# A change to a kernel

A Trainium2 kernel in Tile. Each change is traced through the code before it is run; then its result is given, and at the end why.

## The inputs

From the reference program:

~~~python
D_MODEL = 2048
BATCH = 1
SEQ = 512
DEPTH = 1
CHUNK = 64
Q_BLOCK = 128
HEAD_DIM = 128
N_HEADS = 4
BRANCH_W = N_HEADS * HEAD_DIM
N_BRANCH = 3
LEFT_CHUNKS = 8
BAND = (LEFT_CHUNKS + 1) * CHUNK
MAX_REL = 128
N_REL = 2 * MAX_REL + 1
QKVG_COLS = N_BRANCH * 4 * BRANCH_W
IN_COLS = QKVG_COLS + N_HEADS + N_BRANCH * D_MODEL
EPS = 1e-6
NEG = -1e30
kernel_name = "hybrid_fox_chunkrel_stickbreak_gated"
_drawn_inputs = setup_inputs
def setup_inputs(seed: int = 0) -> dict:
    key = jax.random.key(seed)
    ks = jax.random.split(key, 10)
    f32 = jnp.float32
    x = jax.random.normal(ks[0], (BATCH, SEQ, D_MODEL), f32)
    norm_g = 1.0 + 0.02 * jax.random.normal(ks[1], (DEPTH, D_MODEL), f32)
    w_in = jax.random.normal(ks[2], (DEPTH, D_MODEL, IN_COLS), f32) * D_MODEL ** -0.5
    b_f = 3.0 + 0.1 * jax.random.normal(ks[3], (DEPTH, N_HEADS), f32)
    b_gate = 0.02 * jax.random.normal(ks[4], (DEPTH, N_BRANCH * D_MODEL), f32)
    qk_norm_g = 1.0 + 0.02 * jax.random.normal(ks[5], (DEPTH, 4, HEAD_DIM), f32)
    rel_bias = 0.5 * jax.random.normal(ks[6], (DEPTH, N_HEADS, N_REL), f32)
    w_up = jax.random.normal(ks[7], (DEPTH, N_BRANCH, BRANCH_W, D_MODEL), f32) * BRANCH_W ** -0.5
    w_out = jax.random.normal(ks[8], (DEPTH, D_MODEL, D_MODEL), f32) * D_MODEL ** -0.5
    return {"x": x, "norm_g": norm_g, "w_in": w_in, "b_f": b_f, "b_gate": b_gate,
            "qk_norm_g": qk_norm_g, "rel_bias": rel_bias, "w_up": w_up, "w_out": w_out}
def setup_inputs(seed=0):
    import zlib
    import numpy as np
    out = dict(_drawn_inputs(seed))
    spreads = {}
    factors = {'norm_g': 7.098, 'b_f': 22.229, 'b_gate': 8.0, 'qk_norm_g': 8.0, 'rel_bias': 3.167}
    for name, (base, spread) in spreads.items():
        noise = np.random.default_rng([zlib.crc32(name.encode()), seed]).standard_normal(out[name].shape)
        drawn = base * np.exp(spread * noise) if base else spread * noise
        out[name] = __import__('jax').numpy.asarray(drawn.astype(out[name].dtype))
    for name, factor in factors.items():
        out[name] = (out[name] * factor).astype(out[name].dtype)
    return out
~~~

## The kernel

This version passes the check below. Parts that the changes do not touch are left out, as marked.

~~~python
import math
from contextlib import ExitStack
import concourse.bass as bass
import concourse.tile as tile
from concourse import mybir
from concourse._compat import with_exitstack
F32 = mybir.dt.float32
F32R = mybir.dt.float32r
BF16 = mybir.dt.bfloat16
AF = mybir.ActivationFunctionType
ALU = mybir.AluOpType
AX = mybir.AxisListType
P = 128
HP = P // 2
S = 512
D = 2048
HD = 128
NH = 4
W = 512
NB = 3
KT = D // P
QB = S // P
DT = D // P
UK = 8
NQ = 4
HS = S // 2
# ... lines 27 to 29 left out
LA = 2
A, B, C = 0, 1, 2
Q, K, V, G = 0, 1, 2, 3
PE, ACT, DVE = 0, 1, 2
MARGIN = 0.25
class Event:
    def __init__(self, t=None):
        self.t = t
class Slots:
    def __init__(self, n, kept=0):
        self.free, self.kept = [0.0] * n, kept
class Task:
    def __init__(self, gen, slack, ready):
        self.gen, self.slack, self.ready = gen, slack, ready
        self.prev, self.fin = None, 0.0
        self.engine = self.cost = self.due = self.wait = None
class Flow:
    LATE = (0.3, 0.12, 0.12)
    def __init__(self):
        self.clock = [0.0] * 3
        self.idle = [0.0] * 3
        self.now = self.fin = 0.0
        self.tasks = []
    def set(self, event):
        event.t = self.fin
    def give(self, slots, n=1):
        slots.free += [self.fin] * n
    def spawn(self, gen, slack, ready=None):
        task = Task(gen, slack, self.now if ready is None else ready)
        self.tasks.append(task)
        self.advance(task)
    def advance(self, task):
        while True:
            self.ready = task.ready
            w = task.wait
# ... lines 65 to 70 left out
            task.wait = w
# ... lines 72 to 93 left out
            task.wait = None
    def run(self):
        while self.tasks:
# ... lines 97 to 105 left out
            assert best is not None, [
                (t.gen.__qualname__.split(".")[-1], t.gen.gi_frame.f_lineno,
                 (len(t.wait[0].free), t.wait[1]) if isinstance(t.wait, tuple) else "event") for t in self.tasks]
# ... lines 109 to 118 left out
def mm_us(n, x=1):
    return x * max(0.115, n / 2400 + 0.0133)
def act_us(n, x=1):
    return x * (0.075 + 0.00095 * n)
def dve_us(n, x=1):
    return x * (0.1 + 0.00105 * n)
@with_exitstack
def hybrid_kernel(
    ctx: ExitStack,
    tc: tile.TileContext,
    xT: bass.AP,
    xn: bass.AP,
    begin: bass.AP,
# ... lines 132 to 137 stand in the diff
    w_out: bass.AP,
    out: bass.AP,
):
    nc = tc.nc
    PS = bass.MemoryType.PSUM
    cp = ctx.enter_context(tc.tile_pool(name="cp", bufs=1))
    xp = ctx.enter_context(tc.tile_pool(name="xp", bufs=NX))
    wp = ctx.enter_context(tc.tile_pool(name="wp", bufs=3))
    tp = ctx.enter_context(tc.tile_pool(name="tp", bufs=NT))
    sp = ctx.enter_context(tc.tile_pool(name="sp", bufs=8))
    dp = ctx.enter_context(tc.tile_pool(name="dp", bufs=1, space=bass.MemoryType.DRAM))
    pa = ctx.enter_context(tc.tile_pool(name="pa", bufs=4, space=PS))
    pt = ctx.enter_context(tc.tile_pool(name="pt", bufs=4, space=PS))
    uid = [0]
    def nm(s):
        uid[0] += 1
        return f"{s}_{uid[0]}"
    flow = Flow()
    spawn, set_, give = flow.spawn, flow.set, flow.give
    t2s, atts, raws, xps = Slots(NT, KEPT), Slots(4), Slots(NR), Slots(NX)
    accs = [Slots(2), Slots(1), Slots(1)]
    def t2(s, dt=F32):
        return tp.tile([P, S], dt, tag="t2", name=nm(s))
    def small(s):
        return sp.tile([P, 1], F32, tag="small", name=nm(s))
    def acc(i=0):
        return pa.tile([P, S], F32, tag=f"acc{i}", name=nm("acc"), bufs=1 if i else 2)
    def att():
        return pt.tile([P, S], F32, tag="att", name=nm("att"))
    def f(ap):
        return ap.bitcast(F32)
    def blk(i):
        return slice(i * P, (i + 1) * P)
    LH, RH = slice(0, HS), slice(HS, S)
    def two(ap):
        return ap.rearrange("p (h s) -> p h s", h=2)
    class Parts:
        def __init__(self, s, ev=None):
            self.t = xp.tile([P, 2, 2, HS], F32R, tag="x", name=nm(s))
            self.hi, self.lo = self.t[:, :, 0, :], self.t[:, :, 1, :]
            self.ev = ev or [Event(), Event()]
# ... lines 179 to 182 left out
    def pair_of(name, dt=F32R):
        return t2(name + "h", dt), t2(name + "l", dt)
    def split(hi, lo, src, n, ev=None, due=(), hi_ev=None):
        yield (ACT, act_us(n), *due)
        nc.scalar.activation(hi, src, AF.Copy)
        if hi_ev is not None:
            set_(hi_ev)
        yield (DVE, dve_us(n), *due)
        nc.vector.tensor_sub(lo, src, f(hi))
        if ev is not None:
            set_(ev)
    def minus(to, a, b):
        nc.vector.scalar_tensor_tensor(to, a, -1.0, b, op0=ALU.mult, op1=ALU.subtract)
    def mm3(ps, lh, ll, rh, rl, start, stop, more=False):
        nc.tensor.matmul(ps, lh, rh, start=start, stop=False, skip_group_check=more)
        nc.tensor.matmul(ps, lh, rl, start=False, stop=False, skip_group_check=more)
        nc.tensor.matmul(ps, ll, rh, start=False, stop=stop, skip_group_check=more)
    def mm(ps, w, x, start=False, stop=False, more=False):
        nc.tensor.matmul(ps, w, x, start=start, stop=stop, skip_group_check=more)
    line = [0.0, 0.0]
    def landing(ready, kb):
        line[0] = max(line[0], ready) + 0.5
        line[1] = max(line[1], line[0] + 1.0) + kb / (340.0 if line[1] < 60.0 else 370.0)
        return line[1] + 1.5
    def fetch(to, src, ready, kb, queue=nc.sync):
        i = queue.dma_start(to, src)
        if len(first) < N_FIRST and queue is nc.sync:
            first.append(tc.keep_in_program_order(i))
        return Event(landing(ready, kb))
    def add_up(to, src, ready, kb):
        nc.gpsimd.dma_start(to, src, accum_op=ALU.add)
        line[1] = max(line[1], ready + 1.0) + kb / 170.0
        return Event(line[1] + 2.5)
# ... lines 216 to 236 left out
    identf = cp.tile([P, P], F32, name="identf")
# ... lines 238 to 251 left out
    nc.vector.tensor_copy(w2[:, KT * NH:], zerof[:, :32])
    def small_parts():
        yield DVE, 0.8
        nc.vector.tensor_copy(w2[:, :KT * NH].rearrange("p (k h) -> p k h", k=KT), wf)
# ... lines 256 to 258 left out
    t2s.free.pop()
    ctx.enter_context(tc.manual_schedule(engines={mybir.EngineType.PE, mybir.EngineType.Activation,
                                                  mybir.EngineType.DVE}))
    units = []
    side = {}
    cur = [0]
    def at(u, g, slack=5.0):
        side.setdefault(u, []).append((g, slack))
    class Unit:
# ... lines 268 to 274 stand in the diff
            return self.raw
        def split_done(self):
            give(raws)
# ... lines 278 to 284 stand in the diff
        for s in u.srcs:
            yield raws, 1
            t = raw_tile(u.shape)
# ... lines 288 to 296 stand in the diff
                yield ACT, act_us(n // 2)
                nc.scalar.activation(u.hi[:, 2 * h:2 * h + 2, :], u.source()[:, 2 * h:2 * h + 2, :], AF.Copy)
                if h == 0:
                    set_(u.ready_hi)
# ... lines 301 to 306 stand in the diff
    raw_hi = [Event() for _ in range(KT)]
    raw_ev = [Event() for _ in range(KT)]
    gained = [Event() for _ in range(KT)]
    used_q = [Event() for _ in range(KT)]
    used_f = [Event() for _ in range(NQ)]
    x1 = [Parts("x1", [raw_ev[k], Event()]) for k in range(UK)]
    x2 = [Parts("x2", [raw_ev[k + UK]] * 2) for k in range(UK)]
    xs = x1 + x2
    t23 = [None] * UK
    t4 = [None] * (UK // 2)
    xraw, x_in = [None] * KT, [Event() for _ in range(KT)]
    first_ps = att()
    atts.free.pop()
    del xps.free[UK:]
# ... lines 321 to 324 left out
    def prep_x(kt):
        due = (2.5 + 2.7 * place[kt],)
        yield x_in[kt]
        x, g, h, lo = xraw[kt], gn[:, kt:kt + 1], xs[kt].hi, xs[kt].lo
# ... lines 329 to 336 left out
        nc.vector.scalar_tensor_tensor(lo, two(x), g, f(h), op0=ALU.mult, op1=ALU.subtract)
# ... lines 338 to 346 left out
    def rsqrt(y, ps, n, tmp, size, done=None):
        t, w, v = tmp
        yield ACT, act_us(size)
        nc.scalar.activation(t, ps, AF.Ln, bias=epsc, scale=1.0 / n)
        yield ACT, act_us(size)
        nc.scalar.activation(v, ps, AF.Identity, bias=nhepsc, scale=-0.5 / n)
# ... lines 353 to 355 left out
        nc.scalar.activation(t, t, AF.Exp, scale=-0.5)
# ... lines 357 to 362 left out
    rstd, rstd_ev, begin_free = [x_begin], Event(), Event()
    small_n = cp.tile([P, 6, QB], F32, name="small_n")
    rcol, rcol_s = small_n[:, 0, :], small_n[:, 1, :]
# ... lines 366 to 388 left out
        ps = att()
        yield PE, 0.9
        nc.tensor.matmul(ps, onef, dg, start=True, stop=True)
# ... lines 392 to 397 left out
    def by_norm(c, src=None):
        yield rstd_ev
        yield DVE, dve_us(S)
        nc.vector.tensor_mul(c, c if src is None else src, rstd[0][:c.shape[0], :])
    def combos(k):
        due = (DUE[0] + 0.5 * k,)
        late = (DUE[1] + 0.5 * k,)
# ... lines 405 to 418 left out
        h, lo, ev = x1[k].half(1)
# ... lines 420 to 422 left out
        h, lo, ev = t23[k].half(0)
        yield from split(h, lo, b[:, RH], HS, ev, late)
        h, lo, ev = t23[k].half(1)
# ... lines 426 to 430 left out
        if k % 2 == 0:
            t4[k // 2] = Parts("t4")
            set_(t4_ev[k // 2])
        yield t4_ev[k // 2]
        h, lo, ev = t4[k // 2].half(k % 2)
        yield from split(h, lo, b[:, LH], HS, ev, late)
        give(t2s)
    t4_ev = [Event() for _ in range(UK // 2)]
    def strassen_ops(x1, x2, t23, t4):
        def part(ts, i):
            return lambda k: ts[k] and ts[k].both(i)
        return {1: part(x1, 0), 2: part(x2, 0), 3: part(x2, 1), 5: part(x1, 1), 6: part(t23, 0), 7: part(t23, 1),
                4: lambda k: t4[k // 2] and t4[k // 2].both(k % 2)}
    def halves(c):
        return [w_col[c, 0], w_col[c, 1]]
    class Pair(Unit):
        def __init__(self, task, i):
# ... lines 448 to 454 stand in the diff
            return self.task.there[self.p]
        def source(self):
            return self.task.w[self.p]
        def split_done(self):
            if self.p in (3, 4, 7):
                give(raws)
    class PairTask:
        def __init__(self, src1, src2, ops, c1_done=None, c2r_done=None, c2_done=None, late=False, rest=None,
                     x1_first=False, plain_end=False):
            self.plain_end = plain_end
            self.src, self.ops, self.late, self.rest = (*src1, *src2), ops, late, rest
            self.done = {"c1": c1_done, "c2r": c2r_done, "c2": c2_done}
            self.order = (1, 5, 2, 3, 6, 7, 4) if late else (1, 2, 6, 5, 7, 3, 4)
            if x1_first:
                self.order = (1, 5, 6, 2, 7, 3, 4)
# ... lines 470 to 475 stand in the diff
        def load(self):
            a11, a12, a21, a22 = self.src
            for p, srcs in ((5, (a21, a22)), (1, (a11,)), (2, (a12,)), (7, (a11, a21)), (4, (a22,))):
                yield raws, 1
                t = self.w[p] = raw_tile()
                ev = fetch(t, srcs[0], flow.ready, 512)
                if len(srcs) > 1:
                    ev = add_up(t, srcs[1], ev.t, 512)
                self.there[p].t = ev.t
            self.w[6], self.w[3] = self.w[1], self.w[2]
        def sums(self):
            w, there = self.w, self.there
            n = dve_us(UK * P)
            yield there[5]
            yield self.unit(1).ready
            yield DVE, n
            nc.vector.tensor_add(w[1], w[1], w[5])
            set_(there[6])
            spawn(self.free(5), 1.0)
            yield there[2]
            yield self.unit(2).ready
            yield DVE, n
            nc.vector.tensor_add(w[2], w[2], w[1])
            set_(there[3])
            spawn(self.free(6), 1.0)
        def free(self, p):
            yield self.unit(p).ready
            give(raws)
# ... lines 504 to 510 stand in the diff
                more = onto is not None
                if more:
                    yield self.ev[onto]
                    self.ps[p] = self.ps[onto]
                else:
                    yield accs[bank], 1
                    self.ps[p] = acc(bank)
                def high(first):
                    for j in range(UK):
                        yield lambda: self.ops[p](j) is not None
                        r, _, ev = self.ops[p](j)
                        yield ev
                        start, stop = first and j == 0 and not more, not first and j == UK - 1
                        if single:
                            yield PE, mm_us(HS)
                            mm(self.ps[p][:, LH], u.hi[:, j, :], r[:, 0, :], start, stop, more)
                            yield PE, mm_us(HS)
                            mm(self.ps[p][:, LH], u.hi[:, j, :], r[:, 1, :], more=more)
                        else:
                            yield PE, mm_us(S)
                            mm(two(self.ps[p]), u.hi[:, j, :], r, start, stop, more)
                def low(first):
                    yield u.ready
                    for j in range(UK):
                        yield lambda: self.ops[p](j) is not None
                        _, x, ev = self.ops[p](j)
                        yield ev
                        yield PE, mm_us(HS)
                        mm(self.ps[p][:, LH], u.lo[:, j, :], x, first and j == 0 and not more,
                           not first and j == UK - 1, more)
                steps = (low, high) if u.low_first else (high, low)
                for first, step in zip((True, False), steps):
                    yield from step(first)
            return go
        def after_of(self, i):
# ... lines 546 to 561 left out
            def late():
                ps, bank = self.ps[p][:, LH], accs[self.bank[p]]
# ... lines 564 to 595 left out
                if p == 6:
                    yield ev[3]
                    yield h
                    add(self.c1[:, RH], self.c1[:, RH], self.u[:, LH])
                    finished("c1", self.c1)
                elif p == 7:
                    yield ev[3]
                    yield h
                    minus(self.c2[:, RH], self.c2[:, RH], self.u[:, RH])
                    finished("c2r", self.c2[:, RH])
                elif p == 4:
                    give(t2s)
                    finished("c2", self.c2)
            def go():
                if i == 0 and self.rest is not None:
                    spawn(self.rest(self), 1.0)
# ... lines 612 to 618 stand in the diff
                    nc.scalar.activation(self.u, ps, AF.Copy)
                elif p == 5:
                    yield from new("v")
                    yield a
                    nc.scalar.activation(self.v, ps, AF.Copy)
                elif p == 2:
# ... lines 625 to 627 left out
                    give(bank)
                    yield from new("c1")
                    yield from fold(self.c1[:, LH], self.u)
                    if self.order[1] == 5:
                        give(t2s)
                elif p == 6:
# ... lines 634 to 663 left out
                else:
                    yield lambda: hasattr(self, "c2")
                    c = self.c2[:, LH]
                    if self.plain_end:
                        yield self.c2_ev
                        yield h
                        nc.vector.tensor_sub(c, c, ps[:, LH])
                    else:
                        yield ACT, act_us(HS)
                        nc.scalar.activation(c, ps[:, RH], AF.Copy, scale=-1.0)
                        yield h
                        nc.vector.tensor_sub(c, c, ps[:, LH])
                    give(bank)
                    finished("c2", self.c2)
# ... lines 678 to 685 stand in the diff
        T = S // 32
        lf = cp.tile([P, 4 * T], F32, name="lf")
        parts = cp.tile([P, NQ, T], F32, name="lf_parts")
        v, u, s, p = (lf[:, i * T:(i + 1) * T] for i in range(4))
        yield f_ev
        nc.sync.dma_start(parts, fd.rearrange("(n h) (c t) -> n (h c) t", h=NH, t=T).rearrange("n c t -> c n t"))
        yield Event(f_ev.t + 6.0)
# ... lines 693 to 697 left out
        nc.vector.scalar_tensor_tensor(u, v, -1.0, v, op0=ALU.mult, op1=ALU.min)
# ... lines 699 to 719 left out
    class Head:
        def __init__(self, n, h, last=False):
            self.n, self.h, self.last = n, h, last
            self.prev = heads[-1] if heads else None
            heads.append(self)
            self.hl = [None] * QB
            self.c, self.ev, self.count = {}, {}, {}
        def event(self, *key):
            return self.ev.setdefault(key, Event())
# ... lines 729 to 731 left out
        def got(self, r):
            def go(c):
                self.c[r] = c
                set_(self.event(r))
                return
                yield
            return go
# ... lines 739 to 780 left out
        def parts_of(self, j):
            if j < 3:
                yield t2s, 2
                h, lo = pair_of("a")
# ... lines 785 to 811 left out
        def soft_scores(self, i):
# ... lines 813 to 830 left out
            nc.vector.tensor_tensor_reduce(out=p, in0=ps, in1=self.bias[:, :m] if n == A else self.bias[:, S - m:],
                                           scale=1.0, scalar=-3e38, op0=ALU.add, op1=ALU.max, accum_out=mx)
# ... lines 833 to 866 left out
        def stick_scores(self, i):
# ... lines 868 to 885 left out
            t, r = t2("lk")[:, :m], t2("lr")[:, :m]
            yield ACT, act_us(m)
            nc.scalar.activation(t, z, AF.Abs)
            yield ACT, act_us(m)
            nc.scalar.activation(t, t, AF.Exp, scale=-1.0)
            yield ACT, act_us(m)
            nc.scalar.activation(t, t, AF.Ln, bias=1.0)
            yield ACT, act_us(m)
            nc.scalar.activation(r, z, AF.Relu)
            yield DVE, 0.12 + 0.0022 * m
            nc.vector.tensor_tensor_scan(t[:, ::-1], t[:, ::-1], r[:, ::-1], 0.0, op0=ALU.add, op1=ALU.add)
            give(t2s)
            yield DVE, dve_us(m)
            nc.vector.tensor_sub(z, z, t)
            give(t2s)
# ... lines 901 to 932 stand in the diff
            yield a
            nc.scalar.activation(y, g, AF.Abs)
            yield a
            nc.scalar.activation(y, y, AF.Exp, scale=-1.0)
            yield a
            nc.scalar.activation(y, y, AF.Ln, bias=1.0)
            yield v
            nc.vector.scalar_tensor_tensor(y, g, 0.0, y, op0=ALU.min, op1=ALU.subtract)
# ... lines 941 to 945 left out
            set_(self.event("g"))
        def av(self):
# ... lines 948 to 963 left out
            give(atts)
            set_(self.event("y"))
            if not self.last:
                yd[self.n, self.h] = dp.tile([P, S], F32, name=nm("yd"))
                nc.sync.dma_start(yd[self.n, self.h], self.y)
                stored(t2s, 1, 256)
        def stages(self):
            s, t = (OFF["s1"], OFF["t1"]) if self.last else (OFF["s"], OFF["t"])
            v, o = (OFF["v1"], OFF["av1"]) if self.last else (OFF["v"], OFF["av"])
            one = lambda fn, i: lambda: fn(i)
            if self.n == C:
                g = [(0, one(self.plain, K)), (0, one(self.plain, Q)), (OFF["cs"] - 2, self.stick_start)]
                g += [(OFF["cs"] + i, one(self.stick_scores, i)) for i in range(QB)]
                g += [(OFF["ct"] + i, one(self.soft_trans, i)) for i in range(QB)]
            else:
# ... lines 979 to 985 stand in the diff
        return halves(NB * 4 * NH + n * DT + d)
    ops = strassen_ops(x1, x2, t23, t4)
    gates = [(n, d) for n in range(NB) for d in range(0, DT, 2)]
    def spill(n, d, c):
        gl[n, d] = dp.tile([P, S], F32, name=nm("gl"))
        nc.sync.dma_start(gl[n, d], c)
        stored(t2s, 1, 256)
    def gate_units(late=False, x1_first=False):
        n, d = gates.pop(0)
        def keep(i):
            def go(c):
                yield from by_norm(c)
                spill(n, d + i, c)
# ... lines 999 to 1005 stand in the diff
                if i == 0:
                    for r in (Q, K, V, G):
                        yield pools[r], 1
                        ps[r] = att() if r in (V, G) else acc(1 + r)
                kts = range(*spans[i])
                per = len(kts)
                for part in range(3):
                    if part == 2:
                        yield u.ready
                    for j, kt in enumerate(kts):
                        yield (raw_hi[kt], raw_ev[kt], raw_ev[kt])[part]
                        yield PE, mm_us(S, 4)
                        x = xs[kt].lo if part == 1 else xs[kt].hi
                        for r in (Q, K, V, G):
                            w = u.lo if part == 2 else u.hi
                            mm(two(ps[r]), w[:, r * per + j, :], x, kt + part == 0, kt + part == KT + 1)
                        if part == 2:
                            set_(used_q[kt])
            return go
        def take(r):
            yield t2s, 1
            c = t2("c")
            if r in (Q, V):
                yield ACT, act_us(S)
                nc.scalar.activation(c, ps[r], AF.Copy)
            else:
# ... lines 1032 to 1037 stand in the diff
            def go():
                kts = [2 * i + j + h for h in (0, UK) for j in range(2)]
                for kt in kts:
                    yield gained[kt]
                yield Event(flow.ready + 2.0)
                yield PE, 1.1
                for j, kt in enumerate(kts):
                    nc.tensor.matmul(first_ps[32 * j:32 * j + 32, :], w2[:, NH * kt:NH * kt + 32], xraw[kt],
                                     start=i == 0, stop=i == NQ - 1, skip_group_check=True, tile_position=(0, 32 * j))
                set_(used_f[i])
                if i == NQ - 1:
                    spawn(take_f(), 1.0, flow.fin)
            return go
        def take_f():
            yield rstd_ev
# ... lines 1053 to 1055 left out
            give(atts)
            for j in range(NQ):
                nc.sync.dma_start(fd[NH * j:NH * (j + 1), :], v[32 * j:32 * j + NH, :])
            stored(t2s, 1, 64)
            f_ev.t = flow.fin + 4.0
        for i in range(NQ):
            at(len(units) + i + 2, logits(i))
        def after():
            for r in (Q, K, V, G):
                spawn(take(r), 1.0, flow.fin)
            return
            yield
        srcs = [w_one[i] for i in range(N_ONE)] + [w_two[i] for i in range(len(SPANS) - N_ONE)]
        return [Unit(mms(i), after if sp[1] == KT else None, shape=(4 * (sp[1] - sp[0]), P), srcs=[srcs[i]])
                for i, sp in enumerate(spans)]
# ... lines 1071 to 1098 stand in the diff
    def freed(slots, n, event=None):
        def go():
            slots.free += [flow.fin] * n
            if event is not None:
                set_(event)
            return
            yield
        return go
    for u, n in ((end - 4, UK), (end - 1, UK), (end, UK), (end + 1, UK // 2)):
        at(u, freed(xps, n))
    def split_y(i):
        def go():
            n, h = (C, B, A)[i // NH], i % NH
            if (n, h) == (A, NH - 1):
                yield last_head.event("y")
                t = last_head.y
            else:
                yield t2s, 1
                t = t2("yr")
                yield fetch(t, yd[n, h], flow.now, 256)
            yield xps, 1
            ys[i] = Parts("y", [y_ev[i]] * 2)
            yield from split(ys[i].hi, ys[i].lo, two(t), S, y_ev[i])
            give(t2s)
# ... lines 1123 to 1126 left out
    def gates_of(d):
        evs = []
# ... lines 1129 to 1133 left out
        for n, ev in zip((C, B, A), evs):
# ... lines 1135 to 1139 left out
    def up_units(d):
        pss, m, evs = [None] * NB, [None], [Event() for _ in range(NB)]
        def mms(i):
            def go(u):
                ks = range(6 * i, 6 * i + 6)
# ... lines 1145 to 1195 left out
    def merged_b(k, b):
# ... lines 1197 to 1202 left out
        ev = Event()
# ... lines 1204 to 1213 left out
        parts, ev = t2("m4", F32R), Event()
# ... lines 1215 to 1217 left out
        ready = up_half if k < 6 else up_done
# ... lines 1219 to 1221 left out
        ev = Event()
# ... lines 1223 to 1233 left out
    def out_pair(e):
        evs = [Event(), Event()]
# ... lines 1236 to 1263 left out
        late = e == 0
        src = [[w_out[e + i, 0], w_out[e + i, 1]] for i in range(2)]
# ... lines 1266 to 1269 left out
    def loads():
# ... lines 1271 to 1283 left out
        for i, sp in enumerate(spans):
# ... lines 1285 to 1290 left out
            if i >= N_FROM:
                for _ in range(N_PER):
# ... lines 1293 to 1296 left out
        for u in units[len(spans):]:
            yield from load_unit(u)
    def stream():
        ends_low = False
        for i, u in enumerate(units):
            cur[0] = i
            for g, slack in side.pop(i, ()):
                spawn(g(), slack, flow.fin)
            for j in range(LA + 1) if i == 0 else (i + LA,):
# ... lines 1306 to 1314 stand in the diff
            yield from u.mms(u)
            if u.after is not None:
                spawn(u.after(), 0.0, flow.fin)
    warm = onef.bitcast(BF16)
    for _ in range(WARM):
        nc.tensor.matmul(first_ps[:, :2 * P], warm[:, :P], warm, start=True, stop=True)
    line[:] = 0.8, 1.9
    flow.fin = 3.5
    spawn(loads(), 0.0, 0.0)
    for kt in range(KT):
        spawn(prep_x(kt), 5.0)
    spawn(small_parts(), 2.0, 9.0)
    for k in range(UK):
        spawn(combos(k), 5.0)
    spawn(stream(), 1e9)
    flow.run()
    assert not side, side
NT = 20
KEPT = 1
AHEAD = 0.4
WARM = 19
SPANS = [(0, 1), (1, 2)] + [(k + h, k + h + 2) for k in range(0, UK, 2) for h in (0, UK)][1:]
# ... lines 1337 to 1343 stand in the diff
_OUT = (DT, P, S)
def kernel(**inputs):
    import numpy as np
    import concourse.bacc as bacc
    from concourse.bass_utils import run_bass_kernel_spmd
    g = {k: np.ascontiguousarray(v) for k, v in inputs.items()}
    w = g["w_in"][0]
    nq = NB * 4 * W
    w_col = np.concatenate([w[:, :nq], w[:, nq + NH:]], axis=1).reshape(2, UK, P, -1, P).transpose(3, 0, 2, 1, 4)
# ... lines 1353 to 1361 stand in the diff
    at = np.clip(np.arange(P)[:, None] + S - P - np.arange(S)[None, :], -128, 128) + 128
    arrays = {
        "xT": xT,
        "xn": g["x"][0].reshape(QB, P, DT // NQ, S).transpose(0, 2, 1, 3),
        "begin": np.concatenate([xT[0], consts[0]], axis=1),
# ... lines 1367 to 1372 stand in the diff
        "w_out": g["w_out"][0].reshape(2, UK, P, DT, P).transpose(3, 0, 2, 1, 4),
    }
    arrays = {k: np.ascontiguousarray(v) for k, v in arrays.items()}
    nc = bacc.Bacc("TRN2", target_bir_lowering=False, num_devices=1)
    args = [nc.dram_tensor(f"in_{k}", v.shape, mybir.dt.from_np(v.dtype), kind="ExternalInput").ap()
            for k, v in arrays.items()]
    args.append(nc.dram_tensor("out_0", _OUT, F32, kind="ExternalOutput").ap())
# ... lines 1380 to 1383 left out
    return np.ascontiguousarray(o.reshape(D, S).T).reshape(1, S, D)
~~~

## The check

Each version is built for the chip and then run in the instruction-level simulator with its race detector on. The run must end, and the outputs must be finite and agree with the reference within bounds. A version can fail by a data race, a semaphore race, a deadlock, NaN or inf, wrong values, a read of memory that it has not written, or a refusal by the build. The simulator fills memory that was never written with NaN and refuses most reads of bytes that still belong to an earlier tile. Tile gives a tile its slot at its first write; tiles of one tag take their slots in the order in which the code first writes them, while other ready work may be reordered; a deadlock over slots is found when the kernel is built. The race detector takes semaphore waits and drains, with what follows from them, as order. Queue order serves between TensorE's matmuls and transposes, except in the row-tile case below; on another engine it does not order a compute instruction's write after an earlier compute instruction's read, whatever the distance. It also counts as data races, when nothing orders them, two engines on one PSUM bank and 32-partition quadrant, reads included; two matmuls from different row tiles of one tiling mode into one bank and quadrant; and two Pool instructions in which different Q7 cores both read or both write the same 16 partitions, the cores being counted from each operand's start partition. A wait on an engine's compute instruction covers its earlier compute instructions. Most reads of SBUF or PSUM bytes last written under another tensor's name are refused, padding included.

## Change 1, to the kernel above

~~~diff
--- before.py
+++ after.py
@@ -132,6 +132,7 @@
     consts: bass.AP,
     w_one: bass.AP,
     w_two: bass.AP,
+    w_v: bass.AP,
     w_col: bass.AP,
     rel: bass.AP,
     w_up: bass.AP,
@@ -268,7 +269,7 @@
         def __init__(self, mms, after=None, shape=(UK, P), srcs=()):
             self.shape, self.mms, self.after, self.srcs = list(shape), mms, after, srcs
             self.ready_hi, self.ready, self.there, self.raw = Event(), Event(), Event(), None
-            self.low_first = False
+            self.low_first, self.turns, self.opens = False, False, True
         def source_there(self):
             return self.there
         def source(self):
@@ -278,7 +279,7 @@
     def raw_tile(shape=(UK, P)):
         return wp.tile([P] + list(shape), F32, tag="raw", name=nm("raw"), bufs=NR)
     def load_unit(u):
-        if isinstance(u, Pair):
+        if isinstance(u, (Pair, VUnit)):
             if u is u.task.units[0]:
                 yield from u.task.load()
             return
@@ -288,9 +289,9 @@
             u.raw = t
             u.there.t = fetch(t, s, flow.ready, 4 * u.shape[0] * P * P // 1024, nc.scalar if u is units[0] else nc.sync).t
     def prep(u):
-        n = u.shape[0] * P
-        u.hi = wp.tile([P] + u.shape, F32R, tag="wh", name=nm("wh"), bufs=LA + 1)
-        u.lo = wp.tile([P] + u.shape, F32R, tag="wl", name=nm("wl"), bufs=LA + 1)
+        n = u.shape[0] * u.shape[1]
+        u.w = wp.tile([P, 2] + u.shape, F32R, tag="w", name=nm("w"), bufs=LA + 1)
+        u.hi, u.lo = u.w[:, 0], u.w[:, 1]
         yield u.source_there()
         if u is units[0]:
             for h in range(2):
@@ -301,6 +302,11 @@
             yield DVE, dve_us(n)
             nc.vector.tensor_sub(u.lo, u.source(), f(u.hi))
             set_(u.ready)
+        elif isinstance(u.source(), list):
+            h = u.shape[0] // 2
+            for i, t in enumerate(u.source()):
+                ks, evs = slice(i * h, (i + 1) * h), (u.ready, u.ready_hi) if i else (None, None)
+                yield from split(u.hi[:, ks], u.lo[:, ks], t, n // 2, evs[0], hi_ev=evs[1])
         else:
             yield from split(u.hi, u.lo, u.source(), n, u.ready, hi_ev=u.ready_hi)
         u.split_done()
@@ -448,7 +454,8 @@
             super().__init__(task.mms_of(i), task.after_of(i))
             self.task, self.p = task, task.order[i]
             self.single = task.late or task.plain_end and self.p == 4
-            self.onto = None if task.late else {6: 1, 7: 6, 4: 7, 3: 5}.get(self.p)
+            self.onto = None if task.late else ONTO.get(self.p)
+            self.turns, self.opens = not self.single, self.onto is None
         def source_there(self):
             if self is self.task.units[0]:
                 spawn(self.task.sums(), 1.5)
@@ -470,6 +477,7 @@
             self.w, self.there, self.ps = {}, {p: Event() for p in range(1, 8)}, {}
             self.ev = {p: Event() for p in range(1, 8)}
             self.r, self.r_ev, self.c2_ev = None, Event(), Event()
+            self.bank, self.pools, self.tile = {}, accs, acc
             self.units = [Pair(self, i) for i in range(7)]
         def unit(self, p):
             return self.units[self.order.index(p)]
@@ -504,7 +512,6 @@
         def mms_of(self, i):
             p = self.order[i]
             bank = (0, 1, 2, 0, 0, 1, 2)[i] if self.late else {2: 1, 5: 2, 3: 2}.get(p, 0)
-            self.bank = getattr(self, "bank", {})
             self.bank[p] = bank
             def go(u):
                 single, onto = u.single, u.onto
@@ -612,7 +619,7 @@
                 if self.late:
                     yield from late()
                     return
-                ps, bank = self.ps[p], accs[self.bank[p]]
+                ps, bank = self.ps[p], self.pools[self.bank[p]]
                 if p == 1:
                     yield from new("u")
                     yield a
@@ -678,8 +685,127 @@
                 if ev[p].t is None:
                     set_(ev[p])
             return go
+    class VUnit(Unit):
+        def __init__(self, task, p, kh):
+            super().__init__(task.mms, None, (UK // 2, 2 * P))
+            self.task, self.p, self.kh, self.onto = task, p, kh, ONTO.get(p)
+            self.turns, self.opens = True, self.onto is None and kh == 0
+        def source_there(self):
+            if self is self.task.units[0]:
+                spawn(self.task.sums(), 1.5)
+            return self.task.there[self.p, self.kh]
+        def source(self):
+            return self.task.w[self.p, self.kh]
+        def split_done(self):
+            if self.p in (3, 4):
+                give(raws)
+            elif self.p == 7:
+                give(t2s, 2)
+    class ValueTask:
+        def __init__(self, n, ops):
+            self.n, self.ops = n, ops
+            self.w, self.there = {}, {(p, kh): Event() for p in range(1, 8) for kh in range(2)}
+            self.units = [VUnit(self, p, kh) for p in (1, 2, 6, 5, 7, 3, 4) for kh in range(2)]
+            self.dram = [[dp.tile([P, S], F32, name=nm("vd")) for _ in range(2)] for _ in range(2)]
+            self.kept = [[Event(), Event()], [Event(), Event()]]
+            self.subs = [PairTask((None, None), (None, None), ops, self.keep(0, s), None, self.keep(1, s))
+                         for s in range(2)]
+            self.subs[1].pools, self.subs[1].tile = [atts, accs[0], accs[0]], lambda b: acc() if b else att()
+        def keep(self, g, s):
+            def go(c):
+                yield rstd_ev
+                for i, h in enumerate((LH, RH)):
+                    yield ACT, act_us(HS)
+                    nc.scalar.activation(c[:, h], c[:, h], AF.Copy, scale=rcol[:, 2 * i + s:2 * i + s + 1])
+                nc.sync.dma_start(self.dram[g][s], c)
+                t = landing(flow.fin, 256)
+                t2s.free.append(t)
+                self.kept[g][s].t = t
+            return go
+        def unit(self, p, kh):
+            return next(u for u in self.units if (u.p, u.kh) == (p, kh))
+        def load(self):
+            def src(i, kh):
+                return w_v[self.n, i // 2, i % 2, kh]
+            for p, kh in ((1, 0), (5, 0), (1, 1), (2, 0), (5, 1), (2, 1), (7, 0), (7, 1), (4, 0), (4, 1)):
+                srcs = {5: (2, 3), 1: (0,), 2: (1,), 7: (0, 2), 4: (3,)}[p]
+                if p == 7:
+                    yield t2s, 2
+                    ts = [t2("raw").rearrange("p (j c) -> p j c", j=2) for _ in range(2)]
+                    self.w[p, kh] = ts
+                else:
+                    yield raws, 1
+                    t = self.w[p, kh] = raw_tile((UK // 2, 2 * P))
+                    ts = [t]
+                for i, s in enumerate(srcs):
+                    kb, n = 512 // len(ts), UK // 2 // len(ts)
+                    for c, t in enumerate(ts):
+                        part = src(s, kh)[:, c * n:(c + 1) * n]
+                        if i:
+                            ev = add_up(t, part, ev.t if c == 0 else flow.ready, kb)
+                        else:
+                            ev = fetch(t, part, flow.ready, kb)
+                self.there[p, kh].t = ev.t
+        def sums(self):
+            n = dve_us(UK * P)
+            for a, b, p, q in ((1, 5, 6, 5), (2, 6, 3, 6)):
+                for kh in range(2):
+                    yield self.there[b, kh]
+                    yield self.there[a, kh]
+                    yield self.unit(a, kh).ready
+                    yield DVE, n
+                    nc.vector.tensor_add(self.w[a, kh], self.w[a, kh], self.w[b, kh])
+                    self.w[p, kh] = self.w[a, kh]
+                    set_(self.there[p, kh])
+                    spawn(self.free(q, kh), 1.0)
+        def free(self, p, kh):
+            yield self.unit(p, kh).ready
+            give(raws)
+        def mms(self, u):
+            p, kh = u.p, u.kh
+            blocks = [slice(0, P), slice(P, 2 * P)]
+            def begin(s):
+                sub = self.subs[s]
+                if u.kh == 0 and p not in sub.ps:
+                    if u.onto is not None:
+                        yield sub.ev[u.onto]
+                        sub.ps[p] = sub.ps[u.onto]
+                    else:
+                        yield sub.pools[sub.bank[p]], 1
+                        sub.ps[p] = sub.tile(sub.bank[p])
+            def high(s):
+                yield from begin(s)
+                yield u.ready
+                ps = self.subs[s].ps[p]
+                for j in range(UK // 2):
+                    k = kh * UK // 2 + j
+                    yield lambda: self.ops[p](k) is not None
+                    r, _, ev = self.ops[p](k)
+                    yield ev
+                    yield PE, mm_us(S)
+                    mm(two(ps), r[:, 0, blocks[s]], u.w[:, :, j, :], u.opens and j == 0, False, True)
+            def low(s):
+                yield from begin(s)
+                ps = self.subs[s].ps[p]
+                for j in range(UK // 2):
+                    k = kh * UK // 2 + j
+                    yield lambda: self.ops[p](k) is not None
+                    r, _, ev = self.ops[p](k)
+                    yield ev
+                    yield PE, mm_us(HS)
+                    mm(ps[:, LH], r[:, 1, blocks[s]], u.hi[:, j, :], False, False, True)
+            h, l = high, low
+            steps = ((l, 0), (l, 1), (h, 0), (h, 1)) if u.low_first else ((h, 0), (h, 1), (l, 0), (l, 1))
+            left = [2, 2]
+            for step, s in steps:
+                yield from step(s)
+                left[s] -= 1
+                if kh == 1 and not left[s]:
+                    spawn(self.subs[s].after_of((1, 2, 6, 5, 7, 3, 4).index(p))(), 0.0, flow.fin)
     gl = {}
     yd = {}
+    gd = {}
+    values = {}
     f_ev, f2_ev = Event(), Event()
     fd, fd2 = dp.tile([NQ * NH, S], F32, name="fd"), dp.tile([NH, S], F32, name="fd2")
     def forget_bias():
@@ -901,32 +1027,35 @@
             yield ACT, act_us(m)
             nc.scalar.activation(z, z, AF.Exp)
             set_(self.event("s", i))
-        def v_trans(self):
-            yield self.event(V)
+        def value(self):
+            g, d = self.h // 2, self.h % 2
+            task = values[self.n]
+            for s in range(2):
+                yield task.kept[g][s]
             for j in range(3):
                 yield self.event("hl", j)
-            yield atts, 1
-            yield PE, 0.44
-            ps = att()
-            for b in range(QB):
-                nc.tensor.transpose(ps[:, blk(b)], self.c[V][:, blk(b)], identf)
+            yield t2s, 1
+            t = t2("vr")
+            to = t.rearrange("p (i s d) -> p i s d", i=2, s=2)
+            for s in range(2):
+                ev = fetch(to[:, :, s, :], task.dram[g][s].rearrange("p (i h d) -> p i h d", i=2, h=2)[:, :, d, :],
+                           flow.now, 128)
+            yield ev
+            yield t2s, 2
+            self.v = pair_of("v")
+            yield from split(*self.v, t, S, self.event("v"))
             give(t2s)
-            yield t2s, 2
-            self.v = h, lo = pair_of("v")
-            yield rstd_ev
-            yield ACT, 4 * act_us(P)
-            for b in range(QB):
-                nc.scalar.activation(h[:, blk(b)], ps[:, blk(b)], AF.Copy, scale=rcol[:, b:b + 1])
-            yield DVE, 4 * dve_us(P)
-            for b in range(QB):
-                nc.vector.scalar_tensor_tensor(lo[:, blk(b)], ps[:, blk(b)], rcol[:, b:b + 1], f(h[:, blk(b)]),
-                                               op0=ALU.mult, op1=ALU.subtract)
-            set_(self.event("v"))
-            give(atts)
         def silu(self):
-            yield self.event(G)
-            g = self.c[G]
-            yield from by_norm(g)
+            if (self.n, self.h) in gd:
+                d, ev = gd[self.n, self.h]
+                yield ev
+                yield t2s, 1
+                g = t2("g")
+                yield fetch(g, d, flow.now, 256)
+            else:
+                yield self.event(G)
+                g = self.c[G]
+                yield from by_norm(g)
             yield t2s, 1
             y = self.y = t2("y")
             a, v = (ACT, act_us(S)), (DVE, dve_us(S))
@@ -979,7 +1108,7 @@
                 g = [(0, one(self.normed, K)), (1, one(self.normed, Q)), (s - 2, self.soft_start)]
                 g += [(s + i, one(self.soft_scores, QB - 1 - i if self.n == A else i)) for i in range(QB)]
                 g += [(t + i, one(self.soft_trans, i)) for i in range(QB)]
-            return g, [(v, self.v_trans), (o - 3, self.silu), (o, self.av)]
+            return g, [(v, self.value), (o - 3, self.silu), (o, self.av)]
     def col(n, r, h):
         return halves((n * 4 + r) * NH + h)
     def gate_col(n, d):
@@ -999,7 +1128,16 @@
             return go
         units.extend(PairTask(gate_col(n, d), gate_col(n, d + 1), ops, keep(0), None, keep(1), late,
                               x1_first=x1_first).units)
+    def far(n, h):
+        d, ev = gd[n, h] = dp.tile([P, S], F32, name=nm("gd")), Event()
+        def go(c):
+            yield from by_norm(c)
+            nc.sync.dma_start(d, c)
+            ev.t = landing(flow.fin, 256)
+            t2s.free.append(ev.t)
+        return go
     def first_quad(head):
+        next_g = far(C, 1)
         ps, pools = {}, {Q: accs[1], K: accs[2], V: atts, G: atts}
         def mms(i):
             def go(u):
@@ -1032,6 +1170,9 @@
                 yield DVE, dve_us(S)
                 nc.vector.tensor_copy(c, ps[r])
             give(pools[r])
+            if r == V:
+                yield from next_g(c)
+                return
             head.c[r] = c
             set_(head.event(r))
         def logits(i):
@@ -1071,28 +1212,32 @@
     def schedule(head, a, b):
         for (d, g), base in [(g, a) for g in head.stages()[0]] + [(g, b) for g in head.stages()[1]]:
             at(base + d, g, 3.0 if head.last else 5.0)
+    def value_units(n):
+        values[n] = ValueTask(n, ops)
+        units.extend(values[n].units)
     def first_head(n, h):
         hd = Head(n, h)
         units.extend(first_quad(hd))
         at(OFF["fb"], forget_bias)
+        value_units(n)
         gate_units()
         schedule(hd, OFF["a0"], OFF["b0"])
-    def head(n, h, last=False):
+    def head(n, h, more, last=False):
         hd = Head(n, h, last)
         u0 = len(units)
         units.extend(PairTask(col(n, Q, h), col(n, K, h), ops, hd.got(Q), None, hd.got(K)).units)
-        if not last:
-            gate_units()
-        units.extend(PairTask(col(n, V, h), col(n, G, h), ops, hd.got(V), None, hd.got(G)).units)
-        gate_units()
-        if last:
-            gate_units()
-            gate_units(x1_first=True)
+        for i, what in enumerate(more):
+            if what == "v":
+                value_units(n - 1)
+            elif what == "s":
+                units.extend(PairTask(col(n, G, h), col(n, G, h + 1), ops, hd.got(G), None, far(n, h + 1)).units)
+            else:
+                gate_units(x1_first=last and i == len(more) - 1)
         schedule(hd, u0 + 7, u0 + 21)
         return hd
     first_head(C, 0)
-    for n, h in [(C, 1), (C, 2), (C, 3)] + [(n, h) for n in (B, A) for h in range(NH)]:
-        last_head = head(n, h, (n, h) == (A, NH - 1))
+    for n, h, more in HEADS:
+        last_head = head(n, h, more, (n, h) == (A, NH - 1))
     ys = [None] * 12
     y_ev = [Event() for _ in range(NB * NH)]
     end = len(units) - 1
@@ -1306,9 +1451,9 @@
                 if j < len(units):
                     spawn(prep(units[j]), 2.5, flow.fin)
             yield u.ready_hi
-            if isinstance(u, Pair) and not u.single:
+            if u.turns:
                 low_there = u.ready.t is not None and u.ready.t + AHEAD <= flow.clock[PE]
-                u.low_first = ends_low and u.onto is not None and low_there
+                u.low_first = ends_low and not u.opens and (low_there or isinstance(u, VUnit))
                 ends_low = not u.low_first
             else:
                 ends_low = False
@@ -1337,7 +1482,10 @@
 N_ONE = 2
 NX = 28
 NR = 6
-OFF = dict(cs=3, ct=12, s=11, t=17, v=1, av=8, s1=8, t1=13, v1=0, av1=3, fb=24, a0=11, b0=20)
+ONTO = {6: 1, 7: 6, 4: 7, 3: 5}
+HEADS = [(C, 1, "gg"), (C, 2, "sgg"), (C, 3, "gv"), (B, 0, "sgg"), (B, 1, "ggg"), (B, 2, "sgg"), (B, 3, "gv"),
+         (A, 0, "sgg"), (A, 1, "gg"), (A, 2, "sgg"), (A, 3, "gggg")]
+OFF = dict(cs=3, ct=12, s=11, t=17, v=1, av=8, s1=8, t1=13, v1=0, av1=3, fb=24, a0=11, b0=23)
 DUE = 45.0, 55.0
 N_FIRST = 48
 N_FROM, N_PER = 5, 3
@@ -1353,9 +1501,10 @@
     bf = np.repeat(g["b_f"][0], P // NH).reshape(P, 1)
     consts = [g["norm_g"][0].reshape(KT, P).T, g["qk_norm_g"][0].T, bf, g["b_gate"][0].reshape(NB * DT, P).T,
               w[:, nq:nq + NH].reshape(KT, P, NH).transpose(1, 0, 2).reshape(P, KT * NH)]
+    vals = w[:, :nq].reshape(2, 2, UK // 2, P, NB, 4, 2, 2 * P)[:, :, :, :, :, V]
     rel = g["rel_bias"][0]
     xT = g["x"][0].T.reshape(DT, P, S)
-    cols = [C * 4 * NH + r * NH for r in range(4)]
+    cols = [C * 4 * NH + c for c in (Q * NH, K * NH, G * NH + 1, G * NH)]
     def first(k0, k1):
         half, k0, k1 = k0 // UK, k0 % UK, (k1 - 1) % UK + 1
         return w_col[cols, half, :, k0:k1, :].transpose(1, 0, 2, 3).reshape(P, -1, P)
@@ -1367,6 +1516,7 @@
         "consts": np.concatenate(consts[1:], axis=1),
         "w_one": np.stack([first(*sp) for sp in SPANS[:N_ONE]]),
         "w_two": np.stack([first(*sp) for sp in SPANS[N_ONE:]]),
+        "w_v": vals.transpose(4, 5, 0, 1, 3, 2, 6),
         "w_col": w_col,
         "rel": rel[:, at],
         "w_up": g["w_up"][0][::-1].reshape(2, 6, P, DT, P).transpose(3, 0, 2, 1, 4),
~~~

### Trace

1. Hunks in diff order.
- Signature: new DRAM input `w_v`.
- `Unit`: flags `turns`, `opens`.
- `load_unit`: a `VUnit` loads through its task.
- `prep`: tags `wh` and `wl` merge into tag `w`, shape [P, 2]+shape, bufs 3; new branch for a list source.
- `Pair`, `PairTask`: `ONTO`; `bank`, `pools`, `tile` attributes; `after_of` takes `self.pools`.
- `VUnit`, `ValueTask`: x as stationary operand, V weights as moving; tags `raw`, `t2`, `att`, `acc0`; DRAM tiles `vd`.
- `value` replaces `v_trans`; `silu` may reload g from `gd`.
- `far`, `first_quad`: the V column becomes G of head (C,1).
- `head`, `HEADS`, `stream`, `OFF b0`, host layout of `w_v` and `cols`.

2. Host layout. Rows split as (half 2, kh 2, j 4, p 128) = 2048; columns as (n, r, g 2, 256). After taking V the axes are half, kh, j, p, n, g, c; the transpose gives [n, g, half, kh, p, j, c]. `src(i, kh)` is therefore g = i//2, half = i%2, shape [128, 4, 256], the order a11, a12, a21, a22 of `PairTask.src`. The loads 5:(2,3), 7:(0,2), 4:(3,) match the old table. Row tile k = kh*4+j matches `self.ops[p](k)`.

3. `prep`. For shape (4, 256), n = 1024 and `w` holds 2×1024×4 = 8 KiB per partition, equal to the old wh+wl pair of (8,128). Raw tiles stay 4 KiB. SBUF does not grow. For p = 7, each t2 tile is [128, 2, 256], `n = 4 // 2 = 2`, and `u.hi[:, ks]` has the same shape. The accumulating DMA is issued from `nc.gpsimd`, the queue the Trainium skill (DMA: Bandwidth & Descriptors) requires, and Tile orders it after the fetch into the same tile. `ready` is set on i = 1, after both halves.

4. Matmul operands. `high`: stationary `r[:, 0, blocks[s]]` is [128,128] F32R; moving `u.w[:, :, j, :]` is [128, 2, 256], 512 columns into one bank: LH = xh·wh, RH = xh·wl. `low` adds xl·wh into LH. The old form had LH = wh·xh + wl·xh and RH = wh·xl, so both halves still fold to the same sum. `low` reads only `u.hi`, and `stream` has waited `u.ready_hi`; `high` waits `u.ready`.

5. Start flags. `start = u.opens and j == 0`, applied per s, on separate tiles. Can `low` run first on an opening unit? `low_first` contains `not u.opens`, so no. Products 1, 2, 5 at kh = 0 start their banks; 6, 7, 4, 3 add onto 1, 6, 7, 5. No matmul here carries `stop=True`; the Trainium skill (PSUM — Partial Sum Buffer) states that `last_mm` has no observable effect and that a synchronised read in mid-group is allowed. All calls pass `more=True`, the group-check skip. `begin` waits `sub.ev[u.onto]`, set in `after_of` once the read of that bank is traced, so Tile sees read before write.

6. Output meaning. With Strassen on C = A·B, out is now [tokens, columns]. c1 = g 0, LH = token half 0, RH = half 1, partitions = block s of that half. Token block = 2i+s, and `keep` scales by `rcol[:, 2 * i + s]`, the same column the old `v_trans` used for block b. `value` views the tile as (i s d), block 2i+s, and reads DRAM (i h d) at h = `self.h % 2`, g = `self.h // 2`. The layout equals the old transposed tile [token, blk(b)×d]. Both s fetches fill all 512 columns before the split. Is c altered in place while still needed? `keep(0)` runs from `finished("c1")`, as `by_norm` does for gates; the non-late lines for p = 5, 6, 7, 3 are partly left out.

7. PSUM slots. Sub 0 banks: products 1,6,7,4 on acc0, 2 on acc1, 5,3 on acc2. Sub 1: chain on `att`, 2 and 5 on acc0 (2 slots). Sequence: unit (1,0) takes acc0 #1 and one att; (2,0) takes acc1 and acc0 #2; `give(bank)` in the p == 2 branch returns acc0 #2 through `self.pools`; (5,0) takes acc2 and that slot again. Peak acc0 = 2, equal to `bufs=2`. Banks stay 4+4. Does any give go to the wrong pool? `accs[self.bank[p]]` survives only in `late()`, which the subs never enter.

8. Raw slots, NR = 6. Load order takes (1,0), (5,0), (1,1), (2,0), (5,1), (2,1): six tiles; p = 7 uses t2; (4,0), (4,1) need two more. `free(5, kh)` waits for unit (5,kh) to be split, unit index 6 and 7, which needs only earlier units. Units 8, 9 (p = 7) use no raw. So (4,*) get slots after index 6, 7, before index 12, 13. Count: 8 taken; gives are free 5 ×2, free 6 ×2, split_done 3 ×2, 4 ×2 = 8. One give is odd: `free(6, kh)` fires when the tile of (1,kh) is split, after `w[2] += w[6]` has read it, since the spawn follows that add. The slot model holds. The add `w[1] += w[5]` waits `unit(1, kh).ready`, so the split reads first. `self.w[6, kh]` is assigned before `there[6, kh]` is set.

9. t2 slots, NT = 20. The value task takes 4 raw tiles plus two sets of u, v, c1, c2, not all held at once, while scores of the previous head run. A shortage with a cycle would stop `flow.run` at its assert. The (7,*) loads come early, once six raws are taken, and are returned at index 8, 9. The head routines that hold t2 and att are largely left out, so the peak cannot be formed. Balance: `keep` and `far` each return c's slot; `value` takes 3, gives 1, as the old code netted two for `v`; `silu` takes g's slot itself where g was spilled.

10. Schedule. Gates: 12 remain after... count: 24 in total/2 = `range(0,16,2)`×3 = 24 entries; first head 1, HEADS 2+2+1+2+3+2+1+2+2+2+4 = 23. Total 24. "v" at (C,3) builds `values[1]` = B, at (B,3) `values[0]` = A, before their heads. G sources: (C,0) quad, (C,1) `far`, "s" at h = 2 and h = 0 covers h and h+1. `gd` is filled at construction, before `silu` runs. Every head has at least 21 units, except none: QK + two entries ("gv" = 28). First head: 9 quad + 14 + 7 = 30; b0 = 23 is the end of the value units, and `value` waits on `kept` events anyway. `col(n, G, h + 1)` and `G * NH + 1` index head h+1 correctly.

11. Removed waits. `v_trans` waited `rstd_ev`; `keep` and `by_norm` both carry it. DRAM round trips are pool tiles, ordered by Tile.

12. Weighing. No certain fault appears in the printed lines. The riskiest new access is accumulation onto banks without a start flag, closed by `not u.opens` in `low_first` and the wait on `sub.ev[u.onto]`. The open risk is slot exhaustion in t2 or att, or an objection to groups never stopped. The forecast is a pass.

Verdict before the run: it passes the check (chance of passing: 66 in 100).

### Result

The version passed the check.

## Why change 1 passed

A near version read memory that it had not written, or went out of bounds:

~~~text
RuntimeError: Attempt to read data for sbuf tensor w_123_738 (id: 115) accessed memory that's potentially conflicting with
  - w_110_640 (line 293, id: 105)
~~~

From that version to this one:

~~~diff
--- before.py
+++ after.py
@@ -776,4 +776,5 @@
             def high(s):
                 yield from begin(s)
+                yield u.ready
                 ps = self.subs[s].ps[p]
                 for j in range(UK // 2):
@@ -786,5 +787,4 @@
             def low(s):
                 yield from begin(s)
-                yield u.ready
                 ps = self.subs[s].ps[p]
                 for j in range(UK // 2):
@@ -1454,5 +1454,5 @@
             if u.turns:
                 low_there = u.ready.t is not None and u.ready.t + AHEAD <= flow.clock[PE]
-                u.low_first = ends_low and not u.opens and low_there
+                u.low_first = ends_low and not u.opens and (low_there or isinstance(u, VUnit))
                 ends_low = not u.low_first
             else:
~~~

The exposed place is `high` in `ValueTask.mms`. Its moving operand `u.w[:, :, j, :]` spans both halves of the tile, `u.hi` and `u.lo`. `stream` waits only `u.ready_hi`, which `split` sets after the ScalarE copy and before `nc.vector.tensor_sub(lo, src, f(hi))`.

Tile draws dependencies from traced order, so a matmul traced before that subtraction is not made to wait for it. `yield u.ready` at the head of `high` holds the trace until `u.lo` is written. `low` reads only `u.hi[:, j, :]` and needs no such wait.

The near version had the wait in `low` instead. That placement is right for `Pair` in the passing kernel, whose `high` reads `u.hi` alone and whose `low` reads `u.lo`. With weights as the moving operand the roles swap. An opening unit always runs `high` first, so nothing there waited for `u.lo`.

Tag `w` rotates through 3 slots, so an early read meets an earlier tile's bytes. The message shows that: `w_123_738` read where `w_110_640` still stood. It names no instruction; of the printed reads of a `u.lo` half, only the near version's `high` matmul has no wait for `u.ready`, and the third hunk leaves opening units as they were. The refusal rule comes from the check and the message, the ordering from the code. A chip run: not run.

The trace in hindsight. Step 4 decided it: "`high` waits `u.ready`", with `low` reading only `u.hi`. Step 12 ranked unflagged accumulation as riskiest; the near run points to step 4's read.

Step 10: "12 remain" and "24 in total/2" are false; 48 gate columns in pairs give 24 entries, and its sum 1 + 23 holds. Step 8: "get slots after index 6, 7" is too late as an earliest point; `free(6, kh)` returns raw slots once units 4 and 5 are split.

Steps 4 to 6 rested on left-out lines (`both`, the early `ev` sets, the non-late folds), step 9 on unseen head routines. The pass settles `t2` and `att` slot exhaustion and the unstopped groups, in the build and simulator only.

To carry over. When a change swaps stationary and moving operands or merges hi and lo tiles into one operand, list for each matmul which halves it now reads and check that the event it waits on is set after the last of those writes is traced. A wait copied from the old routine can sit on the wrong step.
